# GLU phase: low-half weight splits shared between VectorE and GpSimd, and the first norm's squares accumulated in SBUF on GpSimd

A Trainium2 kernel in raw Bass, reviewed for correctness before it was run.

## The reference

~~~python
import jax
import jax.numpy as jnp
from jax import lax
import numpy as np
D_MODEL = 2048
BATCH = 1
SEQ = 256
DEPTH = 1
DEC_BATCH = 1
DEC_SEQ = 32
PAST_LEN = 128
CHUNK = 64
D_CONV = 1024
CONV_WIDTH = 31
N_HEADS = 16
N_KV_HEADS = 4
HEAD_DIM = 64
GROUP = N_HEADS // N_KV_HEADS
D_ATTN = N_HEADS * HEAD_DIM
KV_DIM = N_KV_HEADS * HEAD_DIM
D_MIX = D_CONV + D_ATTN
IN_COLS = 2 * D_CONV + D_ATTN + 2 * KV_DIM
ROT_DIM = HEAD_DIM // 4
ROPE_THETA = 500000.0
WINDOW = 128
WINDOW_CHUNKS = WINDOW // CHUNK
N_MEM = 256
MEM_HEADS = 4
MEM_HEAD_DIM = 128
D_MEM = MEM_HEADS * MEM_HEAD_DIM
PEER_HEADS = 8
N_KEYS = 128
N_EXPERTS = N_KEYS * N_KEYS
PEER_DK = 256
PEER_TOPK = 16
PEER_BLOCK = 256
EPS = 1e-6
NEG = -1e30
kernel_name = "hymba_conformer_swa_peer_stream_step"
def rmsnorm(x, g):
    xf = x.astype(jnp.float32)
    y = xf * lax.rsqrt(jnp.mean(xf * xf, axis=-1, keepdims=True) + EPS)
    return (y * g.astype(jnp.float32)).astype(x.dtype)
def layernorm(x, g, b):
    xf = x.astype(jnp.float32)
    mu = jnp.mean(xf, axis=-1, keepdims=True)
    var = jnp.mean(jnp.square(xf - mu), axis=-1, keepdims=True)
    y = (xf - mu) * lax.rsqrt(var + EPS) * g.astype(jnp.float32) + b.astype(jnp.float32)
    return y.astype(x.dtype)
def partial_rope(x, pos):
    half = ROT_DIM // 2
    inv_freq = jnp.power(jnp.float32(ROPE_THETA), -(2.0 * jnp.arange(half, dtype=jnp.float32)) / ROT_DIM)
    ang = pos.astype(jnp.float32)[:, None] * inv_freq[None, :]
    cos = jnp.cos(ang)[None, :, None, :]
    sin = jnp.sin(ang)[None, :, None, :]
    xr = x[..., :ROT_DIM].astype(jnp.float32)
    x1, x2 = xr[..., :half], xr[..., half:]
    rot = jnp.concatenate([x1 * cos - x2 * sin, x2 * cos + x1 * sin], axis=-1).astype(x.dtype)
    return jnp.concatenate([rot, x[..., ROT_DIM:]], axis=-1)
def sink_gqa_attention(q, k, v, sinks, mask):
    lead = q.shape[:-3]
    tq, hd = q.shape[-3], q.shape[-1]
    qg = q.reshape(lead + (tq, N_KV_HEADS, GROUP, hd))
    s = jnp.einsum('...qkgd,...skd->...kgqs', qg, k).astype(jnp.float32) * (hd ** -0.5)
    if mask is not None:
        s = jnp.where(mask, s, NEG)
    sink = jnp.broadcast_to(sinks.astype(jnp.float32).reshape(N_KV_HEADS, GROUP, 1, 1), s.shape[:-1] + (1,))
    p = jax.nn.softmax(jnp.concatenate([s, sink], axis=-1), axis=-1)[..., :-1]
    o = jnp.einsum('...kgqs,...skd->...qkgd', p.astype(v.dtype), v)
    return o.reshape(lead + (tq, N_HEADS, hd))
def swa_prompt(q, k, v, sinks):
    b, t = q.shape[:2]
    nc = t // CHUNK
    qc = q.reshape(b, nc, CHUNK, N_HEADS, HEAD_DIM)
    def band(a):
        ac = a.reshape(b, nc, CHUNK, N_KV_HEADS, HEAD_DIM)
        ap = jnp.pad(ac, ((0, 0), (WINDOW_CHUNKS, 0), (0, 0), (0, 0), (0, 0)))
        return jnp.concatenate([ap[:, j:j + nc] for j in range(WINDOW_CHUNKS + 1)], axis=2)
    kb, vb = band(k), band(v)
    offs = jnp.repeat(jnp.arange(WINDOW_CHUNKS + 1) - WINDOW_CHUNKS, CHUNK)
    key_chunk = jnp.arange(nc)[:, None] + offs[None, :]
    mask = (key_chunk >= 0)[None, :, None, None, None, :]
    o = sink_gqa_attention(qc, kb, vb, sinks, mask)
    return o.reshape(b, t, D_ATTN)
def conformer_conv(a, hist, dw_w, dw_b, ln_g, ln_b):
    glu = a[..., :D_CONV] * jax.nn.sigmoid(a[..., D_CONV:])
    xin = jnp.concatenate([hist.astype(glu.dtype), glu], axis=1)
    y = lax.conv_general_dilated(xin, dw_w[:, None, :].astype(xin.dtype), window_strides=(1,), padding='VALID',
                                 dimension_numbers=('NWC', 'WIO', 'NWC'), feature_group_count=D_CONV)
    y = jax.nn.silu(layernorm(y + dw_b, ln_g, ln_b))
    return y, xin[:, -(CONV_WIDTH - 1):]
def memory_kv(mem, norm_mem_g, w_ck, w_cv):
    b = mem.shape[0]
    mn = rmsnorm(mem, norm_mem_g)
    mk = (mn @ w_ck).reshape(b, -1, MEM_HEADS, MEM_HEAD_DIM)
    mv = (mn @ w_cv).reshape(b, -1, MEM_HEADS, MEM_HEAD_DIM)
    return mk, mv
def cross_attention(xn, mk, mv, w_cq, w_co):
    b, t = xn.shape[:2]
    q = (xn @ w_cq).reshape(b, t, MEM_HEADS, MEM_HEAD_DIM)
    s = jnp.einsum('bqhd,bshd->bhqs', q, mk).astype(jnp.float32) * (MEM_HEAD_DIM ** -0.5)
    p = jax.nn.softmax(s, axis=-1)
    o = jnp.einsum('bhqs,bshd->bqhd', p.astype(mv.dtype), mv).reshape(b, t, D_MEM)
    return o @ w_co
def peer_ffn(xn, w_q, sub_keys, u, v):
    b, t, d = xn.shape
    n = b * t
    xf = xn.reshape(n, d)
    q = (xf @ w_q).reshape(n, PEER_HEADS, 2, PEER_DK // 2)
    s = jnp.einsum('nhpd,hpkd->nhpk', q, sub_keys).astype(jnp.float32)
    sv, si = lax.top_k(s, PEER_TOPK)
    cand = (sv[:, :, 0, :, None] + sv[:, :, 1, None, :]).reshape(n, PEER_HEADS, PEER_TOPK * PEER_TOPK)
    cidx = (si[:, :, 0, :, None] * N_KEYS + si[:, :, 1, None, :]).reshape(n, PEER_HEADS, PEER_TOPK * PEER_TOPK)
    tv, tsel = lax.top_k(cand, PEER_TOPK)
    eidx = jnp.take_along_axis(cidx, tsel, axis=-1).reshape(n, PEER_HEADS * PEER_TOPK)
    g = jax.nn.softmax(tv, axis=-1).reshape(n, PEER_HEADS * PEER_TOPK).astype(xn.dtype)
    nb = -(-n // PEER_BLOCK)
    pad = nb * PEER_BLOCK - n
    xb = jnp.pad(xf, ((0, pad), (0, 0))).reshape(nb, PEER_BLOCK, d)
    ib = jnp.pad(eidx, ((0, pad), (0, 0))).reshape(nb, PEER_BLOCK, PEER_HEADS * PEER_TOPK)
    gb = jnp.pad(g, ((0, pad), (0, 0))).reshape(nb, PEER_BLOCK, PEER_HEADS * PEER_TOPK)
    def expert_block(args):
        xt, it, gt = args
        act = jax.nn.gelu(jnp.einsum('nd,ned->ne', xt, u[it]), approximate=False) * gt
        return jnp.einsum('ne,ned->nd', act, v[it])
    y = lax.map(expert_block, (xb, ib, gb)).reshape(nb * PEER_BLOCK, d)[:n]
    return y.reshape(b, t, d)
def layer_forward(h, pos, conv_hist, swa_k_hist, swa_v_hist, mem_k, mem_v,
                  norm_mix_g, w_in, conv_dw_w, conv_dw_b, conv_ln_g, conv_ln_b, swa_sinks, w_out,
                  norm_cross_g, w_cq, w_co, norm_ffn_g, peer_wq, peer_subkeys, peer_u, peer_v):
    b, t = h.shape[:2]
    xn = rmsnorm(h, norm_mix_g)
    proj = xn @ w_in
    c0 = 2 * D_CONV
    a = proj[..., :c0]
    q = partial_rope(proj[..., c0:c0 + D_ATTN].reshape(b, t, N_HEADS, HEAD_DIM), pos)
    k = partial_rope(proj[..., c0 + D_ATTN:c0 + D_ATTN + KV_DIM].reshape(b, t, N_KV_HEADS, HEAD_DIM), pos)
    v = proj[..., c0 + D_ATTN + KV_DIM:].reshape(b, t, N_KV_HEADS, HEAD_DIM)
    if conv_hist is None:
        conv_hist = jnp.zeros((b, CONV_WIDTH - 1, D_CONV), dtype=a.dtype)
    conv_out, new_conv = conformer_conv(a, conv_hist, conv_dw_w, conv_dw_b, conv_ln_g, conv_ln_b)
    if swa_k_hist is None:
        attn_out = swa_prompt(q, k, v, swa_sinks)
        new_k, new_v = k[:, -WINDOW:], v[:, -WINDOW:]
    else:
        k_all = jnp.concatenate([swa_k_hist.astype(k.dtype), k], axis=1)
        v_all = jnp.concatenate([swa_v_hist.astype(v.dtype), v], axis=1)
        attn_out = sink_gqa_attention(q, k_all, v_all, swa_sinks, None).reshape(b, t, D_ATTN)
        new_k, new_v = k_all[:, -WINDOW:], v_all[:, -WINDOW:]
    h = h + jnp.concatenate([conv_out, attn_out], axis=-1) @ w_out
    h = h + cross_attention(rmsnorm(h, norm_cross_g), mem_k, mem_v, w_cq, w_co)
    h = h + peer_ffn(rmsnorm(h, norm_ffn_g), peer_wq, peer_subkeys, peer_u, peer_v)
    return h, new_conv, new_k, new_v
def setup_inputs(seed: int = 0) -> dict:
    key = jax.random.key(seed)
    ks = jax.random.split(key, 32)
    def nrm(k, shape, scale):
        return jax.random.normal(k, shape, jnp.float32) * scale
    def gain(k, shape):
        return 1.0 + 0.01 * jax.random.normal(k, shape, jnp.float32)
    return {
        "x_prompt": nrm(ks[0], (BATCH, SEQ, D_MODEL), 1.0),
        "x_sample": nrm(ks[1], (DEC_BATCH, DEC_SEQ, D_MODEL), 1.0),
        "mem_prompt": nrm(ks[2], (BATCH, N_MEM, D_MODEL), 1.0),
        "cache_conv": nrm(ks[3], (DEPTH, DEC_BATCH, CONV_WIDTH - 1, D_CONV), 0.5),
        "cache_swa_k": nrm(ks[4], (DEPTH, DEC_BATCH, WINDOW, N_KV_HEADS, HEAD_DIM), 1.0),
        "cache_swa_v": nrm(ks[5], (DEPTH, DEC_BATCH, WINDOW, N_KV_HEADS, HEAD_DIM), 1.0),
        "cache_mem_k": nrm(ks[6], (DEPTH, DEC_BATCH, N_MEM, MEM_HEADS, MEM_HEAD_DIM), 1.0),
        "cache_mem_v": nrm(ks[7], (DEPTH, DEC_BATCH, N_MEM, MEM_HEADS, MEM_HEAD_DIM), 1.0),
        "norm_mix_g": gain(ks[8], (DEPTH, D_MODEL)),
        "w_in": nrm(ks[9], (DEPTH, D_MODEL, IN_COLS), D_MODEL ** -0.5),
        "conv_dw_w": nrm(ks[10], (DEPTH, CONV_WIDTH, D_CONV), CONV_WIDTH ** -0.5),
        "conv_dw_b": nrm(ks[11], (DEPTH, D_CONV), 0.01),
        "conv_ln_g": gain(ks[12], (DEPTH, D_CONV)),
        "conv_ln_b": nrm(ks[13], (DEPTH, D_CONV), 0.01),
        "swa_sinks": nrm(ks[14], (DEPTH, N_HEADS), 0.5),
        "w_out": nrm(ks[15], (DEPTH, D_MIX, D_MODEL), D_MIX ** -0.5),
        "norm_cross_g": gain(ks[16], (DEPTH, D_MODEL)),
        "norm_mem_g": gain(ks[17], (DEPTH, D_MODEL)),
        "w_cq": nrm(ks[18], (DEPTH, D_MODEL, D_MEM), D_MODEL ** -0.5),
        "w_ck": nrm(ks[19], (DEPTH, D_MODEL, D_MEM), D_MODEL ** -0.5),
        "w_cv": nrm(ks[20], (DEPTH, D_MODEL, D_MEM), D_MODEL ** -0.5),
        "w_co": nrm(ks[21], (DEPTH, D_MEM, D_MODEL), D_MEM ** -0.5),
        "norm_ffn_g": gain(ks[22], (DEPTH, D_MODEL)),
        "peer_wq": nrm(ks[23], (DEPTH, D_MODEL, PEER_HEADS * PEER_DK), D_MODEL ** -0.5),
        "peer_subkeys": nrm(ks[24], (DEPTH, PEER_HEADS, 2, N_KEYS, PEER_DK // 2), (PEER_DK // 2) ** -0.5),
        "peer_u": nrm(ks[25], (DEPTH, N_EXPERTS, D_MODEL), D_MODEL ** -0.5),
        "peer_v": nrm(ks[26], (DEPTH, N_EXPERTS, D_MODEL), PEER_HEADS ** -0.5),
        "norm_final_g": gain(ks[27], (D_MODEL,)),
    }
def reference(x_prompt, x_sample, mem_prompt, cache_conv, cache_swa_k, cache_swa_v, cache_mem_k, cache_mem_v,
              norm_mix_g, w_in, conv_dw_w, conv_dw_b, conv_ln_g, conv_ln_b, swa_sinks, w_out,
              norm_cross_g, norm_mem_g, w_cq, w_ck, w_cv, w_co,
              norm_ffn_g, peer_wq, peer_subkeys, peer_u, peer_v, norm_final_g):
    pos_p = jnp.arange(x_prompt.shape[1], dtype=jnp.int32)
    pos_s = PAST_LEN + jnp.arange(x_sample.shape[1], dtype=jnp.int32)
    hp, hs = x_prompt, x_sample
    conv_p, k_p, v_p, mk_p, mv_p = [], [], [], [], []
    conv_s, k_s, v_s = [], [], []
    for l in range(DEPTH):
        lw = (norm_mix_g[l], w_in[l], conv_dw_w[l], conv_dw_b[l], conv_ln_g[l], conv_ln_b[l], swa_sinks[l], w_out[l],
              norm_cross_g[l], w_cq[l], w_co[l], norm_ffn_g[l], peer_wq[l], peer_subkeys[l], peer_u[l], peer_v[l])
        mk, mv = memory_kv(mem_prompt, norm_mem_g[l], w_ck[l], w_cv[l])
        hp, c_new, k_new, v_new = layer_forward(hp, pos_p, None, None, None, mk, mv, *lw)
        conv_p.append(c_new)
        k_p.append(k_new)
        v_p.append(v_new)
        mk_p.append(mk)
        mv_p.append(mv)
        hs, c_new, k_new, v_new = layer_forward(hs, pos_s, cache_conv[l], cache_swa_k[l], cache_swa_v[l],
                                                cache_mem_k[l], cache_mem_v[l], *lw)
        conv_s.append(c_new)
        k_s.append(k_new)
        v_s.append(v_new)
    y_prompt = rmsnorm(hp, norm_final_g)
    y_sample = rmsnorm(hs, norm_final_g)
    return (y_prompt, y_sample, jnp.stack(conv_p), jnp.stack(k_p), jnp.stack(v_p), jnp.stack(mk_p), jnp.stack(mv_p),
            jnp.stack(conv_s), jnp.stack(k_s), jnp.stack(v_s))
_drawn_inputs = setup_inputs
def setup_inputs(seed=0):
    import zlib
    import numpy as np
    out = dict(_drawn_inputs(seed))
    spreads = {}
    factors = {'norm_mix_g': 4.559,
     'conv_dw_b': 3.139,
     'conv_ln_g': 4.309,
     'conv_ln_b': 4.744,
     'swa_sinks': 64.0,
     'norm_cross_g': 8.0,
     'norm_mem_g': 5.651,
     'norm_ffn_g': 18.333,
     'norm_final_g': 31.669}
    for name, (base, spread) in spreads.items():
        noise = np.random.default_rng([zlib.crc32(name.encode()), seed]).standard_normal(out[name].shape)
        drawn = base * np.exp(spread * noise) if base else spread * noise
        out[name] = jnp.asarray(drawn.astype(out[name].dtype))
    for name, factor in factors.items():
        out[name] = (out[name] * factor).astype(out[name].dtype)
    return out
~~~

## The kernel before

This version passed the check below.

Parts that the change does not touch are left out, as marked.

~~~python
from contextlib import ExitStack, contextmanager
import concourse.bass as bass
import numpy as np
from concourse import mybir
F32 = mybir.dt.float32
F32R = mybir.dt.float32r
U32 = mybir.dt.uint32
ALU = mybir.AluOpType
ACT = mybir.ActivationFunctionType
AX = mybir.AxisListType
ds = bass.ds
P = 128
D = 2048
DT = D // P
NP_, NS = 256, 32
N = NP_ + NS
MEM = 256
CONV = 1024
CT = CONV // P
TAPS = 31
HIST = TAPS - 1
XW = HIST + NP_ + HIST + NS
YW = XW - HIST
S0 = HIST + NP_
HD = 64
CHUNK = 64
WINDOW = 128
PAST = 128
MH = 4
K16 = 16
NKEYS = 128
EPS = 1e-6
LOWEST = -3.0e38
ROT = 16
THETA = 500000.0
GLU0, VKQ0, MEM0, OUT0, CQ0, CO0, PQ0, U0, V0 = 0, 16, 28, 36, 52, 56, 60, 76, 204
SLOTS = V0 + 128
RAW = 4
AHEAD = 2
MEM_K0, MEM_STEP = 0, 4
MEM_PARTS = 8 * DT // MEM_STEP
MEM_TWICE = 12
CONV_VKQ = 3
LN_K0 = 6
SILU_K = {13: (0, 4), 15: (4, 8)}
CONV_HI_K = {14: (0, 2), 16: (2, 4), 17: (4, 6), 18: (6, 8)}
ROPE = (0, 2, 3, 4, 5, 1, 6, 7, 8, 9)
ROPE_EARLY = 5
RSTD = (1, 0, 0, 1, 0)
XROW_IT, HST_IT = 29, 30
CO_NEXT = {8: 2, 11: 3}
NA = 32
NU = NP_ - NA
UNITS, HEADS = 18, 8
GROUP = P // NA
GROUPS = HEADS // GROUP
PICKS_A = GROUPS * K16
SAMPLE_UNIT, SAMPLE_PAIR = 16, 8
PAIR_ORDER = (0, 1, 4, 2, 5, 3, 6, 7, 8)
PICKS = 32
DC = D // 512
PQ_PARTS = {3: (0, 0), 4: (0, 1), 5: (1, 0), 6: (1, 1), 8: (2, 0), 9: (2, 1), 10: (3, 0), 11: (3, 1), 14: (8, 0)}
PQ_TOP, PQ_EXP, PQ_GATES = {6: 0, 11: 1}, {7: 0, 12: 1}, {7: 0, 12: 1}
PQ_PACK = {9: 0, 14: 1}
PQ_SUMS = {12: 8, 13: 8}
PARTS = {4: (8, 1), 8: (9, 0), 12: (9, 1), 16: (4, 0), 20: (4, 1), 24: (5, 0), 28: (5, 1), 31: (10, 0), 35: (10, 1), 38: (11, 0),
         42: (11, 1), 45: (6, 0), 49: (6, 1), 52: (7, 0), 56: (7, 1), 60: (12, 0), 64: (12, 1), 68: (13, 0), 73: (13, 1),
         77: (14, 0), 81: (14, 1), 85: (15, 0), 90: (15, 1), 95: (16, 0), 99: (16, 1), 103: (17, 0), 107: (17, 1)}
TOP = {12: 4, 28: 2, 42: 5, 56: 3, 73: 6, 90: 7, 107: 8}
EXP = {n + 1: p for n, p in TOP.items()}
GATES = {n + 2: p for n, p in TOP.items()}
PACK = {32: 2, 60: 3}
SUM_UNITS = ((1, 1), (1, 2), (1, 3), (0, 1), (1, 4), (1, 5), (0, 2), (0, 3), (1, 6), (1, 7), (0, 4), (0, 5), (0, 6), (0, 7))
SUMS = {1: 6, 2: 6, 3: 4, 5: 6, 6: 5, 7: 5, 15: 5, 17: 5, 19: 6, 31: 4, 32: 4, 33: 4, 36: 4, 37: 4, 39: 4, 40: 4, 41: 4,
        46: 4, 47: 4, 48: 4, 51: 4, 53: 4, 54: 4, 55: 4, 57: 4, 59: 5, 61: 5, 62: 6, 63: 5, 65: 5, 66: 6,
        76: 4, 78: 4, 79: 4, 80: 4, 82: 4, 84: 4, 86: 4, 88: 4, 93: 8, 94: 8, 96: 8, 98: 8}
DOT_SLOTS = list(range(10, 71, 4)) + [78, 82, 86, 90] + list(range(92, 116, 2))
A_DOTS = {n: g for g, n in enumerate(DOT_SLOTS)}
A_GELUS = {24: 0, 40: 1, 56: 2, 72: 3, 92: 4, 100: 5, 108: 6, 116: 7}
A_CHUNK = 4
WRITES = ((1, 0), (1, 1), (1, 2), (1, 3), (0, 0), (0, 1), (1, 4), (1, 5), (0, 2), (0, 3), (1, 6), (1, 7), (0, 4), (0, 5), (0, 6), (0, 7))
A_PICKS = {(1, 2): {2: 0, 4: 1}, (1, 3): {8: 2}, (0, 0): {8: 3}, (0, 1): {0: 4, 12: 5}, (1, 4): {0: 6, 4: 7}, (1, 5): {0: 8, 6: 9},
           (0, 2): {0: 10, 6: 11}, (0, 3): {0: 12, 6: 13}, (1, 6): {0: 14, 6: 15}, (1, 7): {0: 16, 8: 17}, (0, 4): {2: 18, 10: 19},
           (0, 5): {4: 20}, (0, 6): {0: 21, 4: 22, 9: 23, 13: 24}, (0, 7): {0: 25, 3: 26, 8: 27, 13: 28}}
A_CELLS = {(0, 1): 0, (1, 5): 1, (0, 3): 2, (1, 7): 3, (0, 5): 4}
V_DOTS = {2 * n: n for n in range(PICKS)}
V_GELU = 2 * PICKS
V_ADDS = {V_GELU + 1 + 13 * n // 8: n for n in range(PICKS)}
BLK = 8
NBLK = 128 // BLK
C_ID, C_ONE, C_IOTA, C_ROT, C_COS, C_SIN, C_TOK = 0, 128, 256, 384, 512, 800, 1088
C_W = 1091
Q_GMIX, Q_GCROSS, Q_GMEM, Q_GFFN, Q_GFIN, Q_CW, Q_CB, Q_LG, Q_LB, Q_SINK = 0, 16, 32, 48, 64, 80, 328, 336, 344, 352
Q_W = 364
# ... lines 95 to 124 left out
def build(nc, dr):
    swa = swa_units()
    ctx = ExitStack()
    with ctx:
        def sb(where, name, shape, dt=F32):
            return where.enter_context(nc.sbuf_tensor(name, shape, dt))
        def sem(name):
            return ctx.enter_context(nc.semaphore(name))
# ... lines 133 to 251 left out
        acc = ctx.enter_context(nc.psum_tensor("acc", [P, 4, 512], F32))
        mis = ctx.enter_context(nc.psum_tensor("mis", [P, 4, 512], F32))
# ... lines 254 to 258 left out
        spare = hT[:].rearrange("p a n -> p (a n)")
        part3, sres = spare[0:NS, 0:D], spare[0:NS, D:2 * D]
        ssq, sroot, srstd, stmp = sqt[:, 0:16], sqt[:, 16:20], sqt[:, 20:24], sqt[:, 24:28]
        def bcast(ap, n, axis):
            return ap.unsqueeze(axis).broadcast_to(list(ap.shape[:axis]) + [n] + list(ap.shape[axis:]))
        const_in, par_in = sem("const_in"), sem("par_in")
        mem_in = [sem(f"mem_in{n}") for n in range(4)]
        x_in = [sem(f"x_in{n}") for n in range(4)]
        xg_ready = sem("xg_ready")
        mem_sq, mem_ready, mem_stat = sem("mem_sq"), sem("mem_ready"), sem("mem_stat")
        raw_in = [sem(f"raw_in{n}") for n in range(RAW)]
        hi_done, lo_done, slot_used = sem("hi_done"), sem("lo_done"), sem("slot_used")
        acc_free = sem("acc_free")
        split_hi, split_lo = sem("split_hi"), sem("split_lo")
        sq_done, sq_used = sem("sq_done"), sem("sq_used")
        stat_done, root_done, rstd_done = sem("stat_done"), sem("root_done"), sem("rstd_done")
        pool_own, dve_own = sem("pool_own"), sem("dve_own")
        gate_done, sig_done, sgr_done = sem("gate_done"), sem("sig_done"), sem("sgr_done")
        hist_in, cache_in, conv_dve = sem("hist_in"), sem("cache_in"), sem("conv_dve")
        hist_zero, eps_ready, early_out, top_ready = sem("hist_zero"), sem("eps_ready"), sem("early_out"), sem("top_ready")
        vt_done, vt_out = sem("vt_done"), sem("vt_out")
        rot_done, rope_done = sem("rot_done"), sem("rope_done")
        ln_stat, ln_mean, ln_sq, ln_var, ln_root, ln_scaled, silu_done = (
            sem("ln_stat"), sem("ln_mean"), sem("ln_sq"), sem("ln_var"), sem("ln_root"), sem("ln_scaled"), sem("silu_done"))
        sinks_ready, ln_added, ln_used = sem("sinks_ready"), sem("ln_added"), sem("ln_used")
# ... lines 284 to 307 left out
        out_done = sem("out_done")
        def slot_no(base, i, s, stride=4):
            return base + stride * i + s
        def mem_step(part):
# ... lines 312 to 336 left out
        SWA = dict(units=swa, sems=sw, scores=swa_scores, value=swa_value, result=swa_result, scale=HD ** -0.5)
        block = ctx.enter_context(nc.Block())
        @block.sync
        def _(sp):
            sp.dma_start(par[:], dr["par"]).then_inc(par_in, 16)
            for n in range(4):
                sp.dma_start(hT[:, 4 * n:4 * n + 4, :], dr["xT"][:, 4 * n:4 * n + 4, :]).then_inc(x_in[n], 16)
                if n == 0:
                    sp.dma_start(raw[:, 0], dr["w_mix"][0]).then_inc(raw_in[0], 16)
            sp.dma_start(raw[:, 1], dr["w_mix"][1]).then_inc(raw_in[1], 16)
            sp.dma_start(cst[:], dr["cst"]).then_inc(const_in, 16)
            for s in range(2, RAW):
                sp.dma_start(raw[:, s], dr["w_mix"][s]).then_inc(raw_in[s], 16)
            def stream(name, base, start, n_iters):
                with sp.Fori(start, n_iters) as i:
                    for s in range(4):
                        sp.wait_ge(slot_used, slot_no(base, i, s) - RAW + 1)
                        sp.dma_start(raw[:, s], dr[name][4 * i + s]).then_inc(raw_in[s], 16)
            stream("w_mix", GLU0, 1, 5)
            sp.wait_ge(slot_used, VKQ0)
# ... lines 357 to 361 left out
            for b in range(NBLK):
                if b % 4 == 0:
                    sp.wait_ge(slot_used, MEM0 + b // 4 + 1)
                    s = b // 4
                    sp.dma_start(raw[:, s], dr["w_mem"][4 + s]).then_inc(raw_in[s], 16)
                sp.dma_start(dr["G"][b].rearrange("p j n -> p (j n)").rearrange("p (a c) -> p a c", a=4), bcast(zero[:], 4, 1)).then_inc(zero_out, 16)
            sp.dma_start(dr["ha"].rearrange("p j n -> p (j n)").rearrange("p (a c) -> p a c", a=8), bcast(zero[:], 8, 1)).then_inc(zero_out, 16)
# ... lines 369 to 380 left out
            for n in range(120, 128):
                sp.wait_ge(slot_used, U0 + n - RAW + 1)
                sp.dma_start(raw[:, n % 4], dr["u"][n]).then_inc(raw_in[n % 4], 16)
                if n == 121:
                    sp.wait_ge(h_out, 32)
# ... lines 386 to 396 left out
            sp.wait_ge(hst_out, 16)
            def v_iteration(i, last):
                for s in range(16):
                    b = 2 * i + s // 8
                    sp.wait_ge(slot_used, slot_no(V0, i, s, 16) - RAW + 1)
                    sp.dma_start(raw[:, s % 4], dr["v"][16 * i + s]).then_inc(raw_in[s % 4], 16)
                    if last and s >= 8:
                        continue
# ... lines 405 to 427 left out
        def _(act):
            def hi_next(base, i, s, stride=4):
                n = s + AHEAD
                act.wait_ge(raw_in[n % 4], 16 * (base // 4 + (stride // 4) * i + n // 4 + 1))
                act.activation(wh[:, n % 4], raw[:, n % 4], ACT.Copy).then_inc(hi_done, 1)
            def split(dst, src, gain):
                act.activation(dst, src, ACT.Copy, scale=gain).then_inc(split_hi, 1)
            def one(ap):
                return ap.rearrange("p a n -> p (a n)")
            def norm_root(n, src, which, count, cols=N):
                act.wait_ge(which, count)
                if n:
                    act.wait_ge(rstd_done, n)
                act.activation(root[:, 0:cols], src[:, 0:cols], ACT.Sqrt, bias=eps[:, 0:1], scale=1.0 / D).then_inc(root_done, 1)
            act.wait_ge(par_in, 16)
            for t in range(DT):
                if t % 4 == 0:
                    act.wait_ge(x_in[t // 4], 16)
                if t == 4:
                    act.wait_ge(raw_in[0], 16)
                    act.activation(wh[:, 0], raw[:, 0], ACT.Copy).then_inc(hi_done, 1)
                split(xh[:, t, :], hT[:, t, :], par[:, Q_GMIX + t:Q_GMIX + t + 1])
            act.wait_ge(raw_in[1], 16)
            act.activation(wh[:, 1], raw[:, 1], ACT.Copy).then_inc(hi_done, 1)
            def glu_iteration(i, first=False, last=False):
                for s in range(4):
                    if not (last and s >= 4 - AHEAD):
                        hi_next(GLU0, i, s)
                    if last:
                        for t in range(4 * s, 4 * s + 4):
                            act.activation(xg[:, t, :], hT[:, t, :], ACT.Copy, scale=par[:, Q_GMIX + t:Q_GMIX + t + 1]).then_inc(xg_ready, 1)
                    if first and s == 0:
                        act.wait_ge(eps_ready, 1)
                        norm_root(0, mis[:, 2], sq_used, 8)
                    if s % 2 == 0:
                        act.wait_ge(gate_done, 2 * i + s // 2 + 1)
                        act.activation(gsb[:, 1, :], gsb[:, 0, :], ACT.Sigmoid).then_inc(sig_done, 1)
            glu_iteration(0, True)
            with act.Fori(1, 3) as i:
                glu_iteration(i)
            glu_iteration(3, last=True)
            act.wait_ge(lo_done, VKQ0)
            act.sem_inc(hi_done, OUT0 - VKQ0)
            for n in range(4):
                at = slice(4 * n, 4 * n + 4)
                act.wait_ge(mem_in[n], 16)
# ... lines 474 to 478 left out
            for n, (bank, ln, tiles) in enumerate(((0, P, (0, 2)), (1, P, (2, 3)), (2, CHUNK, (3, 4)), (3, NS, (4, 5)))):
                act.wait_ge(vt_done, 1 + n)
                nt = tiles[1] - tiles[0]
                act.activation(vtok[0:ln, tiles[0]:tiles[1], :],
                               mis[0:ln, bank, 0:256 * nt].rearrange("p (t c) -> p t c", t=nt), ACT.Copy).then_inc(vt_out, 1)
            def attention(A, hooks):
                S, units, n = A["sems"], A["units"], len(A["units"])
                for k in range(n + 4):
                    if k in hooks:
                        hooks[k]()
                    if 0 <= k - 3 < n:
# ... lines 490 to 493 left out
                        R = un["rows"]
                        for m, (a, ln, _) in enumerate(un["pieces"]):
                            last = act.activation(probT[0:ln, 2 * m:2 * m + un["subs"], 0:R],
                                                  mis[0:ln, 2, 256 * m:256 * m + P * un["subs"]].rearrange("p (j r) -> p j r", r=P)[:, :, 0:R], ACT.Copy)
                        last.then_inc(S["turnout"], 1)
                    if 0 <= k - 4 < n:
                        act.wait_ge(S["value"], k - 3)
                        dh, _, src = A["result"](units[k - 4])
                        act.activation(dh, src, ACT.Copy).then_inc(S["valhi"], 1)
                    if k < n:
                        un, r = units[k], k % 2
                        R = un["rows"]
# ... lines 506 to 511 left out
                        if A is SWA:
                            last = act.activation(small[:, r, 8:8 + un["subs"]], small[:, r, 4:4 + un["subs"]], ACT.Exp)
                        last.then_inc(S["prob"], 1)
            def ln_squares():
                act.wait_ge(ln_mean, 2)
                for c in range(4):
                    if c >= 2:
                        act.wait_ge(ln_used, c - 1)
                    act.activation(sqb[:, c % 2], y[:, 2 * c:2 * c + 2, :], ACT.Square).then_inc(ln_sq, 1)
            def ln_rootf():
                act.wait_ge(ln_var, 1)
# ... lines 523 to 528 left out
            def conv_hi(t0, t1):
                for t in range(t0, t1):
                    act.wait_ge(silu_done, t + 1)
                    act.activation(xh[:, t, :], y[:, t, :], ACT.Copy).then_inc(split_hi, 1)
            def mem_root():
                norm_root(1, acc[:, 1], mem_stat, 1, MEM)
# ... lines 535 to 538 left out
            for h in range(2):
                act.wait_ge(vt_done, 5 + h)
                act.activation(mvtok[:, :, 2 * P * h:2 * P * h + 2 * P], mis[:, h, :].rearrange("p (m c) -> p m c", m=2),
                               ACT.Copy).then_inc(vt_out, 1)
            act.wait_ge(split_lo, DT + CT)
            act.wait_ge(slot_used, OUT0)
            act.wait_ge(early_out, 16 * 7)
# ... lines 546 to 550 left out
            def cross_exp(h):
# ... lines 552 to 555 left out
                for t, (rows, src) in enumerate(((P, mis[:, 0, 0:MEM]), (P, mis[:, 0, MEM:2 * MEM]), (NS, sample_bank(h)[0:NS, 0:MEM]))):
                    last = act.activation(cprob[0:rows, r, MEM * t:MEM * t + MEM], src, ACT.Exp, bias=small[0:rows, r, 3 + t:4 + t],
                                          scale=P ** -0.5, accum_out=small[0:rows, r, 6 + t:7 + t])
                last.then_inc(cr["prob"], 1)
            def cross_turnout(h):
                act.wait_ge(cr["turned"], h + 1)
# ... lines 562 to 632 left out
            def gelu_of(it_before):
# ... lines 634 to 636 left out
                act.dma_start(dr["h"][it_before], hbg[:, 4:8, :]).then_inc(h_out, 16)
            def u_iteration(it, gelu=True, hook=None):
                for s in range(4):
                    hi_next(U0, it, s)
# ... lines 641 to 654 left out
            act.sem_inc(gelu_done, 1)
            def row_evac(to, c, count):
                if c == 0:
                    act.wait_ge(xrow_turned, count)
                act.activation(to[:, 512 * c:512 * c + 512], mis[:, c, :], ACT.Copy).then_inc(xrow_out, 1)
            def hst_evac(s):
                if s == 0:
                    act.wait_ge(hst_turned, 1)
                act.activation(hst[0:NS, 512 * s:512 * s + 512], mis[0:NS, s, :], ACT.Copy).then_inc(hst_copied, 1)
            def four_times(count):
                act.wait_ge(xs_ready, count)
                act.activation(xs4[:], bcast(xs[:], P // NS, 2), ACT.Copy).then_inc(xs4_ready, 1)
            def gelu_a(c):
# ... lines 668 to 700 left out
            gelu_of(31)
            def v_iteration(i, last, hook=None):
                for s in range(16):
                    if not (last and s >= 16 - AHEAD):
# ... lines 705 to 724 left out
            final_root(2, NS)
            act.wait_ge(slot_used, V0)
            for n, t in enumerate((1, 0)):
                act.wait_ge(pv_done, n + 1)
                for c in range(DC):
                    act.activation(yout[:, t, 512 * c:512 * c + 512], banks[t][c], ACT.Square,
                                   accum_out=ssq[:, DC * t + c:DC * t + c + 1]).then_inc(fin_sq, 1)
                act.wait_ge(fin_sum, n + 1)
                final_root(t, P)
        @block.vector
        def _(dve):
            own = Own(dve, dve_own)
            def lo_next(base, i, s, stride=4):
                n = s + AHEAD
                dve.wait_ge(hi_done, slot_no(base, i, s, stride) + AHEAD + 1)
                dve.tensor_tensor(wl[:, n % 4], raw[:, n % 4], wh[:, n % 4].bitcast(F32), ALU.subtract).then_inc(lo_done, 1)
            def slot_ready(base, i, s, stride=4):
                dve.wait_ge(slot_used, slot_no(base, i, s, stride) + 1)
            def split(dst, src, gain, hi, count):
                dve.wait_ge(split_hi, count)
                dve.scalar_tensor_tensor(dst, src, gain, hi.bitcast(F32), ALU.mult, ALU.subtract).then_inc(split_lo, 1)
            def one(ap):
                return ap.rearrange("p a n -> p (a n)")
            def norm_recip(n, src, cols=N):
                r, t = rstd[:, RSTD[n], 0:cols], root[:, 0:cols]
                dve.wait_ge(root_done, n + 1)
                own.done(dve.reciprocal(r, t))
                own.wait(0)
# ... lines 753 to 758 left out
                own.wait(0)
                dve.tensor_tensor(r, r, t, ALU.mult).then_inc(rstd_done, 1)
                dve.wait_ge(rstd_done, n + 1)
            dve.sem_inc(acc_free, 4)
            dve.memset(eps[:], EPS).then_inc(eps_ready, 1)
            dve.wait_ge(par_in, 16)
            dve.tensor_scalar(negsink[:], sinks, -1.0, None, ALU.mult).then_inc(sinks_ready, 1)
            for t in range(DT):
                if t == 4:
                    dve.wait_ge(hi_done, 1)
                    dve.tensor_tensor(wl[:, 0], raw[:, 0], wh[:, 0].bitcast(F32), ALU.subtract).then_inc(lo_done, 1)
                split(xl[:, t, :], hT[:, t, :], par[:, Q_GMIX + t:Q_GMIX + t + 1], xh[:, t, :], t + 1)
            dve.wait_ge(hi_done, 2)
            dve.tensor_tensor(wl[:, 1], raw[:, 1], wh[:, 1].bitcast(F32), ALU.subtract).then_inc(lo_done, 1)
            def conv(ct, first, n0, n1):
                for n in range(n0, n1):
                    a = n % 2
# ... lines 776 to 782 left out
                    if n >= 2:
                        own.wait(1)
                    elif not first:
                        dve.wait_ge(conv_dve, ct)
                    if n == 0:
                        own.done(dve.tensor_scalar(cacc[:, 0, :], x, w, par[:, ds(Q_CB + ct, 1)], ALU.mult, ALU.add))
                    elif n == 1:
                        own.done(dve.tensor_scalar(cacc[:, 1, :], x, w, None, ALU.mult))
                    else:
                        own.done(dve.scalar_tensor_tensor(cacc[:, a, :], x, w, cacc[:, a, :], ALU.mult, ALU.add))
            def glu_iteration(i, with_conv, first=False, last=False):
                for s in range(4):
                    if not (last and s >= 4 - AHEAD):
                        lo_next(GLU0, i, s)
                    if first and s == 0:
                        norm_recip(0, mis[:, 2])
                    slot_ready(GLU0, i, s)
                    if s % 2 == 0:
                        if not (first and s == 0):
                            dve.wait_ge(sig_done, 2 * i + s // 2)
                        dve.tensor_tensor(gsb[:, 0, :], acc[:, s, 0:N], rstd[:, 1, :], ALU.mult).then_inc(gate_done, 1)
                        dve.wait_ge(gate_done, 2 * i + s // 2 + 1)
                        dve.sem_inc(acc_free, 1)
                    else:
                        dve.wait_ge(sgr_done, 2 * i + s // 2 + 1)
                        ct = 2 * i + s // 2
                        dve.tensor_tensor(one(glu[:, ds(ct, 1), HIST:HIST + NP_]), acc[:, s, 0:NP_], gsb[:, 2, 0:NP_], ALU.mult)
                        dve.tensor_tensor(one(glu[:, ds(ct, 1), HIST + S0:XW]), acc[:, s, NP_:N], gsb[:, 2, NP_:N], ALU.mult).then_inc(acc_free, 1)
                    if with_conv:
                        conv(i - 1, i == 1, 8 * s, 8 * s + 8)
            dve.wait_ge(const_in, 16)
            glu_iteration(0, False, first=True)
            dve.wait_ge(acc_free, GLU0 + 8)
            dve.wait_ge(hist_zero, 1)
            dve.wait_ge(hist_in, 16)
            glu_iteration(1, True)
            for i in (2, 3):
                dve.wait_ge(acc_free, GLU0 + 4 + 4 * i)
                glu_iteration(i, True, last=i == 3)
            dve.sem_inc(lo_done, OUT0 - VKQ0)
            dve.wait_ge(acc_free, VKQ0 + 4)
            def vkq(n):
                s = n % 4
                slot_ready(VKQ0, 0, n)
                if n < 4:
                    dve.tensor_tensor(kvT[:, s, :], acc[:, s, 0:N], rstd[:, 1, :], ALU.mult).then_inc(acc_free, 1)
                else:
                    for dst, src, r in q_parts(n - 4, acc[:, s, 0:N], rstd[:, 1, :]):
# ... lines 831 to 858 left out
            def attention(A, hooks):
                S, units, n = A["sems"], A["units"], len(A["units"])
                for k in range(n + 4):
                    if k in hooks:
                        hooks[k]()
                    if 0 <= k - 4 < n:
                        dve.wait_ge(S["valhi"], k - 3)
                        dh, dl, src = A["result"](units[k - 4])
                        dve.tensor_tensor(dl, src, dh.bitcast(F32), ALU.subtract).then_inc(S["vallo"], 1)
                    if k < n:
                        un, r = units[k], k % 2
# ... lines 870 to 882 left out
                        else:
                            dve.tensor_scalar(small[0:R, r, 2:2 + m], small[0:R, r, 0:m], -A["scale"], None, ALU.mult).then_inc(S["negmax"], 1)
                    if 0 <= k - 1 < n:
                        un, r = units[k - 1], (k - 1) % 2
# ... lines 887 to 894 left out
                        for j in range(m):
                            p = prob[0:R, (k - 1) % 3, 256 * j:256 * j + un["nk"]]
                            last = dve.tensor_scalar(p, p, small[0:R, r, 10 + j:11 + j], None, ALU.mult)
                        last.then_inc(S["norm"], 1)
            def ln_center():
                dve.wait_ge(ln_stat, 1)
                dve.tensor_scalar(sqt[:], acc[:, 0, 0:N], 1.0 / CONV, None, ALU.mult).then_inc(ln_mean, 1)
                dve.wait_ge(ln_mean, 1)
                dve.tensor_tensor(y[:], y[:], bcast(sqt[:], CT, 1), ALU.subtract).then_inc(ln_mean, 1)
# ... lines 904 to 1027 left out
            def route(un, part):
                S = [stok[:, un, j, :] for j in range(2)]
# ... lines 1030 to 1187 left out
            def act_lo(b, r):
                dve.wait_ge(ah_done, b + 1)
                dve.tensor_tensor(al[:, r], gin[:], ah[:, r].bitcast(F32), ALU.subtract).then_inc(act_ready, 1)
            def pick_add(g):
                dve.wait_ge(pick_in[g % 2], 16 * ((PICKS + g) // 2 + 1))
                if g == 0:
                    dve.wait_ge(sgelu_done, 1)
                    dve.tensor_tensor(asp[:], hs[:, 1, :], gsp[:], ALU.mult).then_inc(sact_ready, 1)
                    dve.wait_ge(sact_ready, 1)
                    dve.tensor_scalar(xrow[:], ring[:, 0, :], asp[:, 0:1], None, ALU.mult).then_inc(vsum_done, 1)
                    return
                dve.wait_ge(vsum_done, g)
# ... lines 1200 to 1214 left out
            def final_rstd(n, rows):
# ... lines 1216 to 1226 left out
                own.wait(0)
            def v_iteration(i, last):
                for s in range(16):
                    if not (last and s >= 16 - AHEAD):
# ... lines 1231 to 1266 left out
        def _(pe):
            def product(out, w, mh, ml, n, before=None, freed=None):
                wr, blocks = w
                for j in range(n):
                    if before:
                        before(j)
                    b = blocks(j)
                    pe.matmul(out, wh[:, wr, b, :], mh(j), start=(j == 0), stop=False)
                    pe.matmul(out, wh[:, wr, b, :], ml(j), start=False, stop=False)
                    ins = pe.matmul(out, wl[:, wr, b, :], mh(j), start=False, stop=(j == n - 1))
                    if freed and j % 4 == 3 and j < n - 1:
                        ins.then_inc(freed, 1)
                return ins
            def slot(base, i, s, mh, ml, cols=N, before=None, stride=4, freed=None):
                g = slot_no(base, i, s, stride)
                pe.wait_ge(lo_done, g + 1)
                pe.wait_ge(acc_free, g + 1)
                product(acc[:, s % 4, 0:cols], (s % 4, lambda j: j), lambda j: mh[:, j, 0:cols], lambda j: ml[:, j, 0:cols],
                        DT, before, freed).then_inc(slot_used, 1)
            def u_slot(i, s, first=False):
                g = slot_no(U0, i, s)
                pe.wait_ge(lo_done, g + 1)
                pe.wait_ge(acc_free, g + 1)
                for j in range(DT):
                    if first:
                        pe.wait_ge(split_lo, 3 * DT + CT + j + 1)
                    pe.matmul(acc[:, s, 0:2 * NU], wh[:, s, j, :], xu[:, j, 0:2 * NU], start=(j == 0), stop=False)
                    ins = pe.matmul(acc[:, s, 0:NU], wl[:, s, j, :], xuh[:, j, :], start=False, stop=(j == DT - 1))
                ins.then_inc(slot_used, 1)
            def squares(n0, bank, cols):
                for c in range(8):
                    n = n0 + c
                    pe.wait_ge(sq_done, n + 1)
                    for j in range(2):
                        ins = pe.matmul(mis[:, bank, 0:cols], ones, sqb[:, n % 2, j, 0:cols], start=(c == 0 and j == 0), stop=(c == 7 and j == 1))
                    ins.then_inc(sq_used, 1)
            slot(GLU0, 0, 0, xh, xl, before=lambda j: pe.wait_ge(split_lo, j + 1))
            pe.wait_ge(const_in, 16)
            squares(0, 2, N)
            for s in range(1, 4):
                slot(GLU0, 0, s, xh, xl)
            with pe.Fori(1, 4) as i:
                for s in range(4):
                    slot(GLU0, i, s, xh, xl)
            for n in range(12):
                pe.wait_ge(raw_in[n % 4], 16 * (VKQ0 // 4 + n // 4 + 1))
                pe.wait_ge(acc_free, VKQ0 + n + 1)
                for j in range(DT):
                    if n == 0 and j % 4 == 0:
                        pe.wait_ge(xg_ready, j + 4)
                    ins = pe.matmul(acc[:, n % 4, 0:N], raw[:, n % 4, j, :], xg[:, j, :], start=(j == 0), stop=(j == DT - 1))
                ins.then_inc(slot_used, 1)
            pe.wait_ge(rstd_done, 1)
            pe.wait_ge(acc_free, VKQ0 + 4 + 12)
            for n, (bank, starts, ln) in enumerate(((0, (0, P), P), (1, (CHUNK,), P), (2, (P + CHUNK,), CHUNK), (3, (NP_,), NS))):
                for a, k0 in enumerate(starts):
# ... lines 1323 to 1348 left out
            def attention(A, hooks, fill):
                S, units, n = A["sems"], A["units"], len(A["units"])
                for k in range(n + 3):
# ... lines 1352 to 1361 left out
                    if 0 <= k - 2 < n:
                        un, r = units[k - 2], (k - 2) % 3
                        R = un["rows"]
# ... lines 1365 to 1383 left out
            def ln_sum():
                pe.wait_ge(rstd_done, 2)
                pe.wait_ge(ln_added, 1)
                pe.matmul(acc[:, 0, 0:N], ones, sqsum[:], start=True, stop=True).then_inc(ln_stat, 1)
            def ln_varf():
                pe.wait_ge(ln_added, 2)
# ... lines 1390 to 1406 left out
            for n in range(MEM_PARTS):
                fill.setdefault(MEM_K0 + mem_step(n), []).append(lambda n=n: mem_part(n // 4, n % 4))
            attention(SWA, {LN_K0 - 1: lambda: pe.wait_ge(rope_done, 10), LN_K0: ln_sum, LN_K0 + 4: ln_varf}, fill)
            pe.wait_ge(acc_free, OUT0 + 4)
            for h in range(2):
# ... lines 1412 to 1508 left out
            for m in range(6, DT):
                if m % 4 == 0:
                    pe.wait_ge(lo_done, CO0 + m // 4 + 1)
                if m >= 8:
                    pe.wait_ge(co_free, m - 7)
                co_part(m, range(MH))
            def normed(j):
                pe.wait_ge(split_lo, 2 * DT + CT + j + 1)
            def pq(i, first):
                for s in range(4):
                    slot(PQ0, i, s, xh, xl, before=normed if first and s == 0 else None, freed=xn_free if i == 3 and s == 3 else None)
                    if first and s == 0:
                        pe.wait_ge(sq_done, 10)
                        total(2)
                        pe.wait_ge(sk_in, 16)
                    if s > 0:
                        scores(i, s - 1, first)
                if i < 3:
                    scores(i, 3, first)
            def scores(i, s, first):
                pe.wait_ge(acc_free, slot_no(PQ0, i, s) + 5)
                if not (first and s < 2):
# ... lines 1531 to 1571 left out
            pe.wait_ge(hst_copied, 4)
            def v_iteration(i, first=False, last=False):
                for s in range(16):
                    g = slot_no(V0, i, s, 16)
                    begin = first and s == 0
                    r, j = s // 8, s % 8
                    if j == 0:
                        pe.wait_ge(act_ready, 2 * i + r + 1)
                    pe.wait_ge(lo_done, g + 1)
                    end = last and s == 15
                    for t in (1, 0):
# ... lines 1583 to 1590 left out
                        if end and t == 1:
                            ins.then_inc(pv_done, 1)
                    ins.then_inc(pv_done if end else slot_used, 1)
                    if begin:
                        residual()
            v_iteration(0, first=True)
            with pe.Fori(1, NBLK // 2 - 1) as i:
                v_iteration(i)
            v_iteration(NBLK // 2 - 1, last=True)
        @block.gpsimd
        def _(pool):
            own = Own(pool, pool_own)
            def one(ap):
                return ap.rearrange("p a n -> p (a n)")
            pool.wait_ge(par_in, 16)
            pool.memset(glu[:, :, 0:HIST], 0.0).then_inc(hist_zero, 1)
            for n in range(8):
                if n % 2 == 0:
                    pool.wait_ge(x_in[n // 2], 16)
                if n >= 2:
                    pool.wait_ge(sq_used, n - 1)
                src = hT[:, 2 * n:2 * n + 2, :]
                pool.tensor_tensor(sqb[:, n % 2], src, src, ALU.mult).then_inc(sq_done, 1)
            pool.dma_start(glu[:, :, S0:S0 + HIST], dr["cconv"]).then_inc(hist_in, 16)
            with pool.Fori(0, 4) as i:
                for s in range(2):
                    n = 2 * i + s
                    pool.wait_ge(sig_done, n + 1)
                    pool.wait_ge(acc_free, GLU0 + 4 + 2 * n)
                    if s == 0:
                        pool.wait_ge(rstd_done, 1)
                    pool.tensor_tensor(gsb[:, 2, :], gsb[:, 1, :], rstd[:, 1, :], ALU.mult).then_inc(sgr_done, 1)
            pool.wait_ge(acc_free, VKQ0 + 4)
            pool.wait_ge(hist_zero, 1)
            pool.wait_ge(hist_in, 16)
            pool.dma_start(dr["nconv_p"], glu[:, :, NP_:NP_ + HIST]).then_inc(early_out, 16)
            pool.dma_start(dr["nconv_s"], glu[:, :, XW - HIST:XW]).then_inc(early_out, 16)
            for t in range(1, CT - 1):
                pool.wait_ge(conv_dve, t + 1)
                if t > 1:
                    own.wait(0)
                own.done(pool.tensor_tensor(sqsum[:], y[:, 0, :] if t == 1 else sqsum[:], y[:, t, :], ALU.add))
            pool.wait_ge(slot_used, MEM0)
            pool.dma_start(ckT[:], dr["ckT"]).then_inc(cache_in, 16)
# ... lines 1635 to 1685 left out
            pool.wait_ge(slot_used, PQ0)
            pool.wait_ge(rstd_done, 4)
            for a in range(4):
                pool.tensor_tensor(xn[:, 4 * a:4 * a + 4, :], hT[:, 4 * a:4 * a + 4, 0:NP_], bcast(rstd[:, 1, 0:NP_], 4, 1), ALU.mult).then_inc(xn_ready, 1)
            def pick(g):
                k = g % PICKS
# ... lines 1692 to 1709 left out
            def own_hidden(c):
                pool.wait_ge(gelu_a_done, c + 1)
                for g in range(A_CHUNK * c, A_CHUNK * c + A_CHUNK):
                    a, r = g // K16, g % K16
                    pool.indirect_dma_start(own_cells, bass.IndirectOffsetOnAxis(ap=packed[:, 1, a, r:r + 1], axis=0), hs_a[:, 1, g:g + 1],
                                            None).then_inc(h_a_out, 16)
            cells_of = dr["G"].rearrange("b p j n -> (b p j n)").unsqueeze(1)
            def write_cells(t, h):
# ... lines 1718 to 1787 left out
def kernel(x_prompt, x_sample, mem_prompt, cache_conv, cache_swa_k, cache_swa_v, cache_mem_k, cache_mem_v,
# ... lines 1789 to 1831 left out
    dr = {n: nc.dram_tensor("in_" + n, x.shape, F32, kind="ExternalInput").ap() for n, x in host.items()}
    for n, shape in outs.items():
        dr[n] = nc.dram_tensor("out_" + n, shape, F32, kind="ExternalOutput").ap()
    dr["h"] = nc.dram_tensor("h", (32, P, 4, NU), F32, kind="Internal").ap()
    dr["ha"] = nc.dram_tensor("h_own", (P, NKEYS, NA), F32, kind="Internal").ap()
    dr["hst"] = nc.dram_tensor("hst_rows", (NS, D), F32, kind="Internal").ap()
    dr["G"] = nc.dram_tensor("G", (NBLK, P, BLK, NP_), F32, kind="Internal").ap()
# ... lines 1839 to 1852 left out
~~~

## The change

The change takes load off VectorE in the GLU phase by giving GpSimd the low-half subtraction of the odd weight slots from slot 5 to slot 15, announced on a new semaphore `odd_lo`. VectorE keeps the even slots and adds 2 to `lo_done` for each, so that later counts stand. The squares of the first RMS norm are now summed on GpSimd into `sqacc`, so TensorE needs two matmuls for them instead of sixteen. The high and low halves of slot 3 are prepared earlier, before the wait for the norm.

~~~diff
--- before.py
+++ after.py
@@ -267,8 +267,9 @@
         xg_ready = sem("xg_ready")
         mem_sq, mem_ready, mem_stat = sem("mem_sq"), sem("mem_ready"), sem("mem_stat")
         raw_in = [sem(f"raw_in{n}") for n in range(RAW)]
         hi_done, lo_done, slot_used = sem("hi_done"), sem("lo_done"), sem("slot_used")
+        odd_lo = sem("odd_lo")
         acc_free = sem("acc_free")
         split_hi, split_lo = sem("split_hi"), sem("split_lo")
         sq_done, sq_used = sem("sq_done"), sem("sq_used")
         stat_done, root_done, rstd_done = sem("stat_done"), sem("root_done"), sem("rstd_done")
@@ -450,16 +451,17 @@
             act.wait_ge(raw_in[1], 16)
             act.activation(wh[:, 1], raw[:, 1], ACT.Copy).then_inc(hi_done, 1)
             def glu_iteration(i, first=False, last=False):
                 for s in range(4):
-                    if not (last and s >= 4 - AHEAD):
+                    if not (last and s >= 4 - AHEAD) and not (first and s == 1):
                         hi_next(GLU0, i, s)
                     if last:
                         for t in range(4 * s, 4 * s + 4):
                             act.activation(xg[:, t, :], hT[:, t, :], ACT.Copy, scale=par[:, Q_GMIX + t:Q_GMIX + t + 1]).then_inc(xg_ready, 1)
                     if first and s == 0:
+                        hi_next(GLU0, 0, 1)
                         act.wait_ge(eps_ready, 1)
-                        norm_root(0, mis[:, 2], sq_used, 8)
+                        norm_root(0, mis[:, 2], sq_used, 1)
                     if s % 2 == 0:
                         act.wait_ge(gate_done, 2 * i + s // 2 + 1)
                         act.activation(gsb[:, 1, :], gsb[:, 0, :], ACT.Sigmoid).then_inc(sig_done, 1)
             glu_iteration(0, True)
@@ -733,12 +735,12 @@
                 final_root(t, P)
         @block.vector
         def _(dve):
             own = Own(dve, dve_own)
-            def lo_next(base, i, s, stride=4):
+            def lo_next(base, i, s, stride=4, count=1):
                 n = s + AHEAD
                 dve.wait_ge(hi_done, slot_no(base, i, s, stride) + AHEAD + 1)
-                dve.tensor_tensor(wl[:, n % 4], raw[:, n % 4], wh[:, n % 4].bitcast(F32), ALU.subtract).then_inc(lo_done, 1)
+                dve.tensor_tensor(wl[:, n % 4], raw[:, n % 4], wh[:, n % 4].bitcast(F32), ALU.subtract).then_inc(lo_done, count)
             def slot_ready(base, i, s, stride=4):
                 dve.wait_ge(slot_used, slot_no(base, i, s, stride) + 1)
             def split(dst, src, gain, hi, count):
                 dve.wait_ge(split_hi, count)
@@ -791,12 +793,14 @@
                     else:
                         own.done(dve.scalar_tensor_tensor(cacc[:, a, :], x, w, cacc[:, a, :], ALU.mult, ALU.add))
             def glu_iteration(i, with_conv, first=False, last=False):
                 for s in range(4):
-                    if not (last and s >= 4 - AHEAD):
-                        lo_next(GLU0, i, s)
                     if first and s == 0:
+                        lo_next(GLU0, 0, 0)
+                        lo_next(GLU0, 0, 1)
                         norm_recip(0, mis[:, 2])
+                    elif s % 2 == 0 and not (last and s >= 4 - AHEAD):
+                        lo_next(GLU0, i, s, count=2)
                     slot_ready(GLU0, i, s)
                     if s % 2 == 0:
                         if not (first and s == 0):
                             dve.wait_ge(sig_done, 2 * i + s // 2)
@@ -1276,11 +1280,14 @@
                     ins = pe.matmul(out, wl[:, wr, b, :], mh(j), start=False, stop=(j == n - 1))
                     if freed and j % 4 == 3 and j < n - 1:
                         ins.then_inc(freed, 1)
                 return ins
-            def slot(base, i, s, mh, ml, cols=N, before=None, stride=4, freed=None):
+            def slot(base, i, s, mh, ml, cols=N, before=None, stride=4, freed=None, odd=False):
                 g = slot_no(base, i, s, stride)
-                pe.wait_ge(lo_done, g + 1)
+                if odd:
+                    pe.wait_ge(odd_lo, 2 * (i - 1) + s // 2 + 1)
+                else:
+                    pe.wait_ge(lo_done, g + 1)
                 pe.wait_ge(acc_free, g + 1)
                 product(acc[:, s % 4, 0:cols], (s % 4, lambda j: j), lambda j: mh[:, j, 0:cols], lambda j: ml[:, j, 0:cols],
                         DT, before, freed).then_inc(slot_used, 1)
             def u_slot(i, s, first=False):
@@ -1292,23 +1299,20 @@
                         pe.wait_ge(split_lo, 3 * DT + CT + j + 1)
                     pe.matmul(acc[:, s, 0:2 * NU], wh[:, s, j, :], xu[:, j, 0:2 * NU], start=(j == 0), stop=False)
                     ins = pe.matmul(acc[:, s, 0:NU], wl[:, s, j, :], xuh[:, j, :], start=False, stop=(j == DT - 1))
                 ins.then_inc(slot_used, 1)
-            def squares(n0, bank, cols):
-                for c in range(8):
-                    n = n0 + c
-                    pe.wait_ge(sq_done, n + 1)
+            slot(GLU0, 0, 0, xh, xl, before=lambda j: pe.wait_ge(split_lo, j + 1))
+            for s in range(1, 4):
+                if s == 3:
+                    pe.wait_ge(const_in, 16)
+                    pe.wait_ge(sq_done, 8)
                     for j in range(2):
-                        ins = pe.matmul(mis[:, bank, 0:cols], ones, sqb[:, n % 2, j, 0:cols], start=(c == 0 and j == 0), stop=(c == 7 and j == 1))
+                        ins = pe.matmul(mis[:, 2, 0:N], ones, sqacc[:, j, :], start=(j == 0), stop=(j == 1))
                     ins.then_inc(sq_used, 1)
-            slot(GLU0, 0, 0, xh, xl, before=lambda j: pe.wait_ge(split_lo, j + 1))
-            pe.wait_ge(const_in, 16)
-            squares(0, 2, N)
-            for s in range(1, 4):
                 slot(GLU0, 0, s, xh, xl)
             with pe.Fori(1, 4) as i:
                 for s in range(4):
-                    slot(GLU0, i, s, xh, xl)
+                    slot(GLU0, i, s, xh, xl, odd=s % 2 == 1)
             for n in range(12):
                 pe.wait_ge(raw_in[n % 4], 16 * (VKQ0 // 4 + n // 4 + 1))
                 pe.wait_ge(acc_free, VKQ0 + n + 1)
                 for j in range(DT):
@@ -1606,21 +1610,27 @@
             pool.memset(glu[:, :, 0:HIST], 0.0).then_inc(hist_zero, 1)
             for n in range(8):
                 if n % 2 == 0:
                     pool.wait_ge(x_in[n // 2], 16)
-                if n >= 2:
-                    pool.wait_ge(sq_used, n - 1)
                 src = hT[:, 2 * n:2 * n + 2, :]
-                pool.tensor_tensor(sqb[:, n % 2], src, src, ALU.mult).then_inc(sq_done, 1)
+                if n == 0:
+                    pool.tensor_tensor(sqacc[:], src, src, ALU.mult).then_inc(sq_done, 1)
+                    continue
+                pool.wait_ge(sq_done, n)
+                own.done(pool.tensor_tensor(sqb[:, 0], src, src, ALU.mult))
+                own.wait(0)
+                pool.tensor_tensor(sqacc[:], sqacc[:], sqb[:, 0], ALU.add).then_inc(sq_done, 1)
             pool.dma_start(glu[:, :, S0:S0 + HIST], dr["cconv"]).then_inc(hist_in, 16)
-            with pool.Fori(0, 4) as i:
-                for s in range(2):
-                    n = 2 * i + s
-                    pool.wait_ge(sig_done, n + 1)
-                    pool.wait_ge(acc_free, GLU0 + 4 + 2 * n)
-                    if s == 0:
-                        pool.wait_ge(rstd_done, 1)
-                    pool.tensor_tensor(gsb[:, 2, :], gsb[:, 1, :], rstd[:, 1, :], ALU.mult).then_inc(sgr_done, 1)
+            for n in range(8):
+                pool.wait_ge(sig_done, n + 1)
+                pool.wait_ge(acc_free, GLU0 + 4 + 2 * n)
+                if n == 0:
+                    pool.wait_ge(rstd_done, 1)
+                pool.tensor_tensor(gsb[:, 2, :], gsb[:, 1, :], rstd[:, 1, :], ALU.mult).then_inc(sgr_done, 1)
+                if 1 <= n < 7:
+                    g = 2 * n + 3
+                    pool.wait_ge(hi_done, GLU0 + g + 1)
+                    pool.tensor_tensor(wl[:, g % 4], raw[:, g % 4], wh[:, g % 4].bitcast(F32), ALU.subtract).then_inc(odd_lo, 1)
             pool.wait_ge(acc_free, VKQ0 + 4)
             pool.wait_ge(hist_zero, 1)
             pool.wait_ge(hist_in, 16)
             pool.dma_start(dr["nconv_p"], glu[:, :, NP_:NP_ + HIST]).then_inc(early_out, 16)
~~~

## The check

The check is the build for the chip, then a run in the instruction-level simulator with its race detector on. The run must end, and the outputs must be finite and agree with the reference within bounds. The ways it can end:

A. it passes
B. a data race: two accesses to the same memory (SBUF, PSUM or DRAM) that nothing orders, a PSUM bank conflict among them
C. a semaphore race: a wait that different increments can meet, or an increment or clear that is not ordered with a wait and can change what the wait sees
D. deadlock or hang: instructions wait on each other for ever, whether the build finds the cycle, the simulator stops, or the run times out
E. NaN or inf turns up in an output or on the way
F. wrong values: finite, but they differ from the reference by more than the check allows
G. a read of memory that was never written or still holds another tile's data, or an access out of bounds
H. the build refuses the kernel: no space, an operand or instruction that the hardware rules do not allow, or a check of the builder such as low-precision accumulation
I. the chip stops the program with an error

## The review, before the run

**Slot counts.** `lo_done` is 2 after the preloads and 4 after `lo_next(GLU0, 0, 0)` and `lo_next(GLU0, 0, 1)`. Slots 4, 6, 8, 10, 12 and 14 add 2 each, giving 16. The unchanged `dve.sem_inc(lo_done, OUT0 - VKQ0)` then gives 36 = `OUT0`. PE's even waits (5, 7, ..., 15) are each met by the right increment. GpSimd splits g = 2n+3 for n = 1..6, that is 5, 7, ..., 15. PE waits `2 * (i - 1) + s // 2 + 1` = 1..6 for the same slots. Safe.

**Reuse of `raw`, `wh`, `wl`.** The load of slot g waits for `slot_used` of g-4. PE reaches that only after `odd_lo` or `lo_done` of that slot. ACT waits for the load and GpSimd waits for `hi_done`, so every overwrite is ordered. Safe.

**Deadlock.** At n, GpSimd issues the `sgr_done` product before it waits for slot 2n+3. That high half needs only PE slot 2n-1 and sigmoid n+1. In the first trip, slots 1 and 2 run on the initial four `acc_free` credits. The squares matmul then runs, and slot 3 already has both halves. No cycle.

**Squares.** `pool.wait_ge(sq_done, n)` orders both the read of `sqacc` and the reuse of `sqb[:, 0]`. `own.wait(0)` orders the add after the square. `sq_done` still ends at 8, so the later `pe.wait_ge(sq_done, 10)` holds. `sq_used` is 1 and `norm_root` waits for 1. `mis[:, 2]` is still read by ACT and then by VectorE through `root_done`. The declaration of `sqacc` is not visible; it must exist already and must not overlap live early buffers.

**Smaller doubts.** One is `then_inc(lo_done, 2)` on a compute instruction. Another is GpSimd writing the operand type of `wl`. Summing in fp32 before the ones-matmul should not hurt numerically.

**Least trusted place: the hand-over of `hi_done` at the end of GLU.** ACT still runs:

`act.wait_ge(lo_done, VKQ0)`
`act.sem_inc(hi_done, OUT0 - VKQ0)`

Before the change, `lo_done` = 16 meant VectorE had split slot 15. VectorE had therefore seen `hi_done` >= 16, and all sixteen high-half activations had completed before the bulk increment.

Now `lo_done` goes from 14 to 16 when slot 14 is split. That proves only `hi_done` >= 15. The sixteenth increment belongs to the slot 15 activation, whose only consumer is GpSimd: at n = 6 it waits `hi_done` >= 16 and reports on `odd_lo`. ACT never waits on `odd_lo`.

ACT's other wait after issuing slot 15's copy is `gate_done` 8. That depends on PE slot 14, sigmoid 7 and, through VectorE's order, `sgr_done` 7. GpSimd issues the `sgr_done` 7 product before its `hi_done` wait for slot 15. No chain shows that the slot 15 activation has finished.

The Trainium skill's "PSUM — Partial Sum Buffer" page says a sequencer-only increment can fire while earlier engine work is in flight. The kernel follows that elsewhere: `dve.wait_ge(gate_done, ...)` stands before `dve.sem_inc(acc_free, 1)`. So `hi_done` may go 15 → 35 → 36. GpSimd's wait for 16 can then be met by the bulk increment, and it would read `wh[:, 3]` before it is written. In the likely timing the copy is long done, so values would be right, but a detector that works from ordering should report it as a semaphore race. The wait needed here is `odd_lo` >= 6 on ACT.

The matching bulk increment of `lo_done` is sound. VectorE first waits `slot_used` >= 16, which follows PE slot 14 and therefore the last +2.

Chances: A 30%, B 7%, C 51%, D 3%, E 1%, F 2%, G 2%, H 3%, I 1%.
Forecast: C

## The result

The version failed with a semaphore race.

~~~text
SemaphoreRace: Activation (I-792) increments semaphore 118:hi_done from 16 to 36 and is not ordered after Pool (I-11506)'s wait for it >= 16, which can be met by Activation (I-776) (incremented it to 16) and also by this update: on hardware the wait may pass after either.
~~~

## The repair

A later version passed the same check. Against the failing version:

~~~diff
--- before.py
+++ after.py
@@ -463,18 +463,19 @@
                         norm_root(0, mis[:, 2], sq_used, 1)
                     if s % 2 == 0:
                         act.wait_ge(gate_done, 2 * i + s // 2 + 1)
                         act.activation(gsb[:, 1, :], gsb[:, 0, :], ACT.Sigmoid).then_inc(sig_done, 1)
             glu_iteration(0, True)
             with act.Fori(1, 3) as i:
                 glu_iteration(i)
             glu_iteration(3, last=True)
             act.wait_ge(lo_done, VKQ0)
+            act.wait_ge(odd_lo, 6)
             act.sem_inc(hi_done, OUT0 - VKQ0)
             for n in range(4):
                 at = slice(4 * n, 4 * n + 4)
                 act.wait_ge(mem_in[n], 16)
                 act.activation(memsq[:, at, :], memT[:, at, :], ACT.Square).then_inc(mem_sq, 1)
                 act.wait_ge(mem_sq, n + 1)
                 for m in range(4 * n, 4 * n + 4):
                     ins = act.activation(memT[:, m, :], memT[:, m, :], ACT.Copy, scale=par[:, Q_GMEM + m:Q_GMEM + m + 1])
                 ins.then_inc(mem_ready, 1)
~~~

## Why

**The fault.** Two parts of the change together cut an ordering that an unchanged pair of ACT lines relied on. These lines close the GLU phase on ScalarE:

`act.wait_ge(lo_done, VKQ0)`
`act.sem_inc(hi_done, OUT0 - VKQ0)`

With `VKQ0` = 16 and `OUT0` = 36, the second line adds 20. It stands for the twenty slots that get no high/low split, and takes `hi_done` from 16 to 36. That is the update named in the message.

**Before the change.** VectorE split every GLU slot, slots 0 and 1 directly and slots 2 to 15 through `lo_next`, adding 1 to `lo_done` each time. The last call split slot 15 after waiting for `hi_done` >= 13 + 2 + 1 = 16. So `lo_done` = 16 proved that the wait for 16 had passed. The bulk increment came after its last GLU consumer.

**After the change.** VectorE adds 1 for each of slots 0 to 3, and 2 for each of slots 4, 6, 8, 10, 12 and 14. That is 4 + 12 = 16, so the total is kept. The last +2 follows the split of slot 14, whose wait is `hi_done` >= 12 + 2 + 1 = 15.

Slot 15 is now GpSimd's. At n = 6, g = 2 * 6 + 3 = 15, and `pool.wait_ge(hi_done, GLU0 + g + 1)` waits for 16. It reports on `odd_lo`, which ACT does not read.

**No other path orders the two.** ACT's last wait before the bulk increment, apart from `lo_done`, is `gate_done` 8. It follows slot 14 on PE and `sgr_done` 7. GpSimd issues the `sgr_done` 7 product at n = 6, before the wait for 16. Later events would prove that the wait had passed, namely `sgr_done` 8 or PE's completion of slot 15, but ACT waits for neither.

The earlier GpSimd waits (6, 8, ..., 14) are covered. Slot 14's completion on PE follows slot 13's, which needs `odd_lo` 5. Only the last wait is exposed.

**The message.** It names Pool's wait for 16, the Activation update that made the value 16, and the update from 16 to 36. The sixteenth `hi_done` increment in ACT's code is slot 15's copy: two preloads plus fourteen `hi_next` calls. In this run the copy's increment came first. The complaint is that the later update could meet the wait too.

**The repair.** It is one line, `act.wait_ge(odd_lo, 6)`, before the bulk increment. GpSimd adds to `odd_lo` once for each n from 1 to 6. The sixth increment sits on the slot 15 subtraction, which follows the wait for 16. The bulk increment is therefore ordered after that wait, and only slot 15's copy can meet it.

This is a cure. It restores the fact that `lo_done` >= 16 used to carry, namely that every GLU consumer of `hi_done` has passed. It adds no cycle: slot 15's copy is issued in the last GLU trip, before the new wait in ACT's order. What GpSimd needs at n = 6 (`sig_done` 7, `acc_free` 16) comes without the bulk increment. The later version passed.

**Not settled.** The run does not show whether the wait could pass early in practice. It also does not show whether a wait by ACT on its own `hi_done` >= 16 would satisfy the detector. That would prove the copy finished but would not order the update after Pool's wait (not run).

## On a chip

Harm is possible in principle but unlikely here. If the sequencer-only increment fired before slot 15's copy finished, GpSimd could subtract an unfinished `wh[:, 3]` and give a wrong low half. But thirteen ScalarE instructions stand between that copy and the increment in the code, and the Trainium skill's "Advanced Engine Details and Errata" page gives that engine a queue of 8, so the copy should have left the queue by then; nothing was run on a chip.

## The review in hindsight

The forecast was right, and so was the cause. The deciding step was not to stop at the matching totals but to ask what `lo_done` = 16 proves: "That proves only `hi_done` >= 15." The review then followed ACT's other wait, `gate_done` 8, back to `sgr_done` 7, and noted that GpSimd issues that product before its `hi_done` wait. It also named the repair, `odd_lo` >= 6 on ACT.

One step showed only one order of the two increments. The review rested the danger on an unfinished copy, "So `hi_done` may go 15 → 35 → 36". The tool reported 16 to 36, with the copy's increment already in. What it objects to is that the bulk update is ordered neither after Pool's wait nor after the copy's increment, whether or not the copy is late in the run. The review's next sentences do allow for the copy being done and still predict the report.

## What to carry to other kernels

When work moves from one engine to another and a semaphore's total is kept by larger increments, check what each remaining wait on it now proves, not only that the counts add up. A bulk increment that skips a semaphore ahead must come after every wait on the lower values, on every engine that waits there, or, as the one of `lo_done` does here, after the last increment that those waits count. If a new consumer reports on a semaphore of its own, a wait for that semaphore on the engine that makes the jump, or for a later event that proves the consumer's wait has passed, puts the jump after the consumer's wait.
